# A change to a kernel

A Trainium2 kernel in raw Bass. Each change is traced through the code before it is run; then its result is given, and at the end why.

## The inputs

From the reference program:

~~~python
D_MODEL = 1024
BATCH = 1
SEQ = 512
DEPTH = 2
DEC_BATCH = 1
DEC_SEQ = 256
PAST_LEN = 128
GRID_W = 64
N_BRANCH = 3
BRANCH_WIDTH = D_MODEL // 2
ROPE_THETA = 10000.0
EPS = 1e-6
NEG = -1e30
A_QK_DIM = 64
A_V_DIM = 2 * A_QK_DIM
A_HEADS = BRANCH_WIDTH // A_V_DIM
A_QK_WIDTH = 2 * A_HEADS * A_QK_DIM
Q_BLOCK = 128
B_HEAD_DIM = 64
B_HEADS = BRANCH_WIDTH // B_HEAD_DIM
NA_KH = 8
NA_KW = 16
C_GROUPS = ((128, 1), (512, 4), (2048, 16))
C_HEAD_DIM = 128
C_HEADS_PER_GROUP = BRANCH_WIDTH // C_HEAD_DIM
C_HEADS = len(C_GROUPS) * C_HEADS_PER_GROUP
C_QKV_WIDTH = C_HEADS * C_HEAD_DIM
C_QBLOCK = 64
COL_A_Q = 0
COL_A_K = COL_A_Q + A_QK_WIDTH
COL_A_V = COL_A_K + A_QK_WIDTH
COL_B_Q = COL_A_V + BRANCH_WIDTH
COL_B_K = COL_B_Q + BRANCH_WIDTH
COL_B_V = COL_B_K + BRANCH_WIDTH
COL_C_Q = COL_B_V + BRANCH_WIDTH
COL_C_K = COL_C_Q + C_QKV_WIDTH
COL_C_V = COL_C_K + C_QKV_WIDTH
COL_Z = COL_C_V + C_QKV_WIDTH
COL_G = COL_Z + N_BRANCH * BRANCH_WIDTH
def setup_inputs(seed: int = 0) -> dict:
    key = jax.random.key(seed)
    ks = jax.random.split(key, 22)
    f32 = jnp.float32
    def nrm(k, shape, s):
        return jax.random.normal(k, shape, f32) * s
    def gain(k, shape):
        return 1.0 + 0.02 * jax.random.normal(k, shape, f32)
    return {
        'x_prompt': nrm(ks[0], (BATCH, SEQ, D_MODEL), 1.0),
        'x_sample': nrm(ks[1], (DEC_BATCH, DEC_SEQ, D_MODEL), 1.0),
        'c_prompt': nrm(ks[2], (BATCH, D_MODEL), 1.0),
        'c_sample': nrm(ks[3], (DEC_BATCH, D_MODEL), 1.0),
        'ln_g': gain(ks[4], (DEPTH, D_MODEL)),
        'w_ada': nrm(ks[5], (DEPTH, D_MODEL, 3 * D_MODEL), D_MODEL ** -0.5),
        'b_ada': nrm(ks[6], (DEPTH, 3 * D_MODEL), 0.02),
        'w_in': nrm(ks[7], (DEPTH, D_MODEL, IN_WIDTH), D_MODEL ** -0.5),
        'qn_a': gain(ks[8], (DEPTH, A_QK_DIM)),
        'kn_a': gain(ks[9], (DEPTH, A_QK_DIM)),
        'lam_q1': nrm(ks[10], (DEPTH, A_QK_DIM), 0.1),
        'lam_k1': nrm(ks[11], (DEPTH, A_QK_DIM), 0.1),
        'lam_q2': nrm(ks[12], (DEPTH, A_QK_DIM), 0.1),
        'lam_k2': nrm(ks[13], (DEPTH, A_QK_DIM), 0.1),
        'subln_a': gain(ks[14], (DEPTH, A_V_DIM)),
        'qn_b': gain(ks[15], (DEPTH, B_HEAD_DIM)),
        'kn_b': gain(ks[16], (DEPTH, B_HEAD_DIM)),
        'rpb_b': nrm(ks[17], (DEPTH, B_HEADS, 2 * NA_KH - 1, 2 * NA_KW - 1), 0.1),
        'qn_c': gain(ks[18], (DEPTH, C_HEAD_DIM)),
        'kn_c': gain(ks[19], (DEPTH, C_HEAD_DIM)),
        'w_br': nrm(ks[20], (DEPTH, N_BRANCH, BRANCH_WIDTH, D_MODEL), BRANCH_WIDTH ** -0.5),
        'w_out': nrm(ks[21], (DEPTH, D_MODEL, D_MODEL), D_MODEL ** -0.5),
    }
def setup_inputs(seed=0):
    import zlib
    import numpy as np
    out = dict(_drawn_inputs(seed))
    spreads = {}
    factors = {'ln_g': 6.128,
     'qn_a': 8.0,
     'kn_a': 8.0,
     'lam_q1': 8.0,
     'lam_k1': 8.0,
     'lam_q2': 16.746,
     'lam_k2': 4.44,
     'subln_a': 8.0,
     'qn_b': 8.0,
     'kn_b': 8.0,
     'rpb_b': 8.0,
     'qn_c': 8.0,
     'kn_c': 8.0}
    for name, (base, spread) in spreads.items():
        noise = np.random.default_rng([zlib.crc32(name.encode()), seed]).standard_normal(out[name].shape)
        drawn = base * np.exp(spread * noise) if base else spread * noise
        out[name] = __import__('jax').numpy.asarray(drawn.astype(out[name].dtype))
    for name, factor in factors.items():
        out[name] = (out[name] * factor).astype(out[name].dtype)
    return out
~~~

## The kernel

This version passes the check below. Parts that the changes do not touch are left out, as marked.

~~~python
from contextlib import ExitStack
import math
import numpy as np
import concourse.bass as bass
from concourse import mybir
F32 = mybir.dt.float32
F32R = mybir.dt.float32r
BF16 = mybir.dt.bfloat16
U16 = mybir.dt.uint16
ALU = mybir.AluOpType
ACT = mybir.ActivationFunctionType
AX = mybir.AxisListType
P = 128
D = 1024
DEPTH = 2
SEQ, DEC = 512, 256
TOK = SEQ + DEC
KC = D // P
BW = D // 2
HK = BW // P
TILES = TOK // P
# ... lines 22 to 26 left out
GROUPS = ((0, SEQ // P, SEQ), (SEQ // P, DEC // P, DEC))
COLS = ((0, SEQ), (SEQ, DEC))
HEADS = 4
# ... lines 30 to 55 left out
PLACE = {w: i for i, (_, w, _) in enumerate(PRODUCTS)}
# ... lines 57 to 80 left out
    def head(kind, h, g=0, middle=False):
# ... lines 82 to 101 left out
    for kind in MERGE_ORDER:
# ... lines 103 to 107 left out
LAYER_UNITS = [layer_units(l) for l in range(DEPTH)]
UNITS = [u for units in LAYER_UNITS for u in units]
AT = {u: n for n, u in enumerate(UNITS)}
# ... lines 111 to 136 left out
def normed_in_order(l):
    if l == 0:
        return [(half, k) for k in range(KC) for half in range(2)]
    return [(half, k) for half in range(2) for k in range(KC)]
def opened(u):
    if u[0] == "q":
        _, l, kind, h, g, t = u
# ... lines 144 to 161 left out
def narrow(a):
    return a[1] == "C" and a[3] < GROUPS[0][1]
# ... lines 164 to 174 left out
def steps():
    out = [{} for _ in range(6)]
    for n, a in enumerate(OPENED):
        if a is None:
            continue
        at = [n, n + 1, n + 2] * 2
# ... lines 181 to 187 left out
def turned_events():
    out = []
    for n, u in enumerate(UNITS):
        if n >= 3 and OPENED[n - 3] is not None and by_rows(OPENED[n - 3]):
            out.append(("y", OPENED[n - 3]))
        if n >= 2 and UNITS[n - 2][0] in "qa":
            out.append(("t", UNITS[n - 2]))
    return out
TURNED = turned_events()
def turned_in_narrow(e):
    return e[0] == "y" and narrow(e[1])
TURNED_BEFORE = {e: next((b for b in reversed(TURNED[:n]) if turned_in_narrow(b) == turned_in_narrow(e)), None)
                 for n, e in enumerate(TURNED)}
def pieces_of(u):
    if u[0] == "q":
        return [("q", *u[1:5], half) for half in range(2)]
    if u[0] == "a":
        return [u]
    if u[0] in "sb":
# ... lines 207 to 237 left out
    out, before = {}, 0
# ... lines 239 to 244 left out
        before = max(before + 1, free + 1, AT[LAYER_UNITS[p[1]][0]] + 8, min(free + 3, FIRST_USE[p] - 3))
# ... lines 246 to 258 left out
    def at(self, event):
        return self.sem, self.value[event]
    def inc(self, event):
        assert self.order[self.told] == event, (self.order[self.told], event)
        self.told += 1
        return self.sem, self.unit
def build(nc, x_in, c_in, w, w_gate, w_branch, w_mod, w_first, rows, cols, ada_first, rpb, ident_in, sum_in, rope_a, rope_c, mask_c, mask_s, mask_b, lam_c, y):
    ctx = ExitStack()
    with ctx:
        place = [16512]
        t_at = {}
        def sb(name, shape, dt=F32, offset=None):
            size = int(np.prod(shape[1:])) * (2 if dt == U16 else 4)
            at = place[0] if offset is None else offset
            t = nc.alloc_sbuf_tensor_at(name, shape, dt, offset=at)
            if offset is None:
                place[0] += -(-size // 32) * 32
            t_at[name] = at
            return t
        act_hi = sb("act_hi", [P, KC, TOK], F32R)
        act_lo = sb("act_lo", [P, KC, TOK], F32R)
        normed = sb("normed", [P, KC, TOK], F32, t_at["act_lo"])
        w_hi, w_lo, w_raw, w_ada = [], [], [], []
        for b in range(RING):
            w_hi.append(sb(f"w_hi{b}", [P, PIECE], F32R))
            w_lo.append(sb(f"w_lo{b}", [P, PIECE], F32R))
            w_raw.append(sb(f"w_raw{b}", [P, PIECE], F32, t_at[f"w_lo{b}"]))
            w_ada.append(sb(f"w_ada{b}", [P, KC, ADA], F32, t_at[f"w_hi{b}"]))
        merged = sb("merged", [P, KC, TOK])
        yz_hi = sb("yz_hi", [P, HK, TOK], F32R)
        yz_lo = sb("yz_lo", [P, HK, TOK], F32R)
        y_t = sb("y_t", [P, HK, TOK], F32, t_at["yz_lo"])
        for b, name in enumerate(("yz_hi", "yz_lo"), RING):
            w_hi.append(sb(f"w_hi{b}", [P, PIECE], F32R, t_at[name]))
# ... lines 293 to 298 stand in the diff
        first_at = ([t_at["w_hi2"], t_at["w_hi3"]] + [t_at["yz_hi"] + 4 * KC * 256 * i for i in range(3)]
                    + [t_at["qkv0"]])
        first_slots = (0, 1, 2, 3, 4, 5, 2, 3)
        first_bufs = [sb(f"first_ada{i}", [P, KC, 256], F32, at) for i, at in enumerate(first_at)]
        first_ada = [first_bufs[i] for i in first_slots]
# ... lines 304 to 308 left out
        assert 2 * (256 + 160) + 2048 <= 3 * TOK + 9 * P
        probs = [sb(f"probs{b}", [P, 1024]) for b in range(2)]
        sig = sb("sig", [P, 2, 512], F32, t_at["probs0"])
        prod = sb("prod", [P, 2, 512], F32, t_at["probs1"])
        first_row = sb("first_row", [P, 2, 256], F32, t_at["probs1"] + 4 * 512)
        row_lam = sb("row_lam", [P, 256], F32, t_at["probs0"])
# ... lines 315 to 320 left out
        qk = sb("qk", [P, 256])
# ... lines 322 to 350 left out
        ident = sb("ident", [P, P])
# ... lines 352 to 390 left out
        ps_score = pt("ps_score", 2)
        ps_pt = pt("ps_pt", 2)
        ps_pv = pt("ps_pv", 1)
        ps_tr = pt("ps_tr", 1)
        def sem(name):
            return ctx.enter_context(nc.semaphore(name))
        def tally(name, events, unit=1):
            return Tally(sem(name), events, unit)
# ... lines 399 to 405 left out
        items = [u for u in UNITS if u[0] == "q"]
# ... lines 407 to 429 left out
        y_kept = [tally(f"y_kept{b}", [(l, p) for l in layers for p in range(b, 2 * KC, 3)], unit=16) for b in range(3)]
# ... lines 431 to 450 left out
        xn_ready = tally("xn_ready", [(l, *c) for l in layers for c in normed_in_order(l)])
        hi_ready = tally("hi_ready", [(l, *c) for l in layers for c in normed_in_order(l)])
        lo_ready = tally("lo_ready", [(l, *c) for l in layers for c in normed_in_order(l)])
# ... lines 454 to 460 left out
        sq_ready = tally("sq_ready", items)
        ssq_ready = tally("ssq_ready", [u for u in items if not heads_first(u)])
        ln_ready = tally("ln_ready", items)
        rstd_ready = tally("rstd_ready", items)
        cos_done = tally("cos_done", roped)
        sin_done = tally("sin_done", roped)
        rope_done = tally("rope_done", roped)
        newton_step = tally("newton_step", [(u, n) for u in items for n in range(3)])
# ... lines 469 to 474 stand in the diff
        ntop_ready = tally("ntop_ready", ATT)
        exp_ready = tally("exp_ready", ATT)
        rden_ready = tally("rden_ready", ATT)
        mix_ready = tally("mix_ready", [a for a in ATT if a[1] == "A"])
        weight_ready = tally("weight_ready", [a for a in ATT if not narrow(a)])
# ... lines 480 to 482 left out
        v_moved = tally("v_moved", [(l, h, t) for l in layers for h in range(HEADS) for t in range(4)], unit=16 * 5)
# ... lines 484 to 538 left out
        ROPE = dict(A=(cos_a, 32), C=(cos_c, 64))
        def slot_of(kind, half, k):
            return (k + 1) % KC if half == 0 and kind in "AB" else k
        def move_views(a, spare, n):
            src = a[:, n, 0:SEQ].rearrange("p (x r k) -> p r k x", r=4, k=8) if n < KC else spare
# ... lines 544 to 547 left out
        def out_views(k, dst):
            prompt = merged[:, k, 0:SEQ].rearrange("p (r k x) -> p r k x", r=4, k=8)
            return ((dst[:, 0:SEQ].rearrange("p (x r k) -> p r k x", r=4, k=8), prompt),
                    (dst[:, SEQ:TOK], merged[:, k, SEQ:TOK]))
        def bank_of(u):
            return (AT[u] % 2) * 512
        def made(u, c0, c1):
            bank = bank_of(u)
            return dict(proj=ps_proj, score=ps_score, turned=ps_pt)[bank_key(u)[0]][:, bank + c0:bank + c1]
        def tile_of(kind, h, g, part, t):
            if kind == "C" and g == 2:
                return own_v[:, t % 5, :] if part == 2 else own_qk[:, t % 2, part, :]
            if kind == "B" and h >= 2 and part == 2 and t == 0:
                return own_v[:, h - 1, :]
            b = 2 if kind == "C" and g == 1 else h % 2
            return qkv[b][:, part, t * P:(t + 1) * P]
        def keys_of(kind, t):
            return 256 if kind in "BC" else GROUPS[group_of(t)][2]
        def turned_y(a):
# ... lines 567 to 572 stand in the diff
            if second(a):
                return probs[0][:, 512 * (n // 2) + 256 + n % 2 * P:512 * (n // 2) + 256 + (n % 2 + 1) * P]
            return probs_t[:, n * P:(n + 1) * P]
        def near_blocks(t):
            return (t, t + 1) if t < 3 else (0, 3)
        def bias_part(t):
            return 0 if t < 3 else t - 2
        def blocks(kind, t):
            g0, n, keys = GROUPS[group_of(t)]
            if kind == "A":
                return [(b * P, 0, g0 + b, slice(0, P)) for b in range(n)]
            if kind == "B":
                tiles = near_blocks(t) if t < 4 else (4, 5)
                return [(m * 512 + b * P, 0, vt, slice(64 * m, 64 * m + 64))
                        for m in range(2) for b, vt in enumerate(tiles)]
            return ([(b * P, 0, g0 + b, slice(0, P)) for b in range(2)]
                    + [(256 + (g - 1) * P, g, t, slice(0, P)) for g in (1, 2)])
        def near(n):
            first = AT[LAYER_UNITS[UNITS[n][1]][0]]
# ... lines 592 to 596 left out
        def _(sp):
            rel_base = RPB_ALL - (RPB_PAD + 7 * 31 + 15)
            def load_biases(l, h):
                if h == 0:
                    sp.wait_ge(*xn_ready.at((l, 1, KC - 1)))
                else:
                    sp.wait_ge(*bias_ready.at((l, h - 1, 3)))
                for m in range(2):
                    src = rpb[l, 2 * h + m]
                    sp.dma_start(rel_p[:, m, :], bass.AP(src.tensor, src.offset + (rel_base + 8 - RP),
                                                         [[1, 16], [31, 8], [1, RP]])).then_inc(rel_p_in.sem, 16)
                for m in range(2):
                    src = rpb[l, 2 * h + m]
# ... lines 610 to 613 left out
            def move_values(l, h, t):
                sp.wait_ge(*act_read.at(("q", l, "C", h, 0, t)))
                if h == 0:
                    sp.wait_ge(*pv_ready.at((l, "B", 2, 3)))
# ... lines 618 to 621 left out
            def load_first(k):
                if first_slots[k] in first_slots[:k]:
                    sp.wait_ge(*first_done.at(first_slots.index(first_slots[k])))
                sp.dma_start(first_ada[k][:], w_first[k]).then_inc(first_in[k], 16)
            for k in range(KC):
                sp.dma_start(merged[:, k, :], x_in[:, k, :]).then_inc(x_loaded[k], 16)
            for dst, src in ((ada_b, ada_first), (sums, sum_in)):
                sp.dma_start(dst[:], src).then_inc(first_small_in, 16)
# ... lines 630 to 650 left out
            def load_branch(g):
# ... lines 652 to 656 left out
                sp.dma_start(wb_raw[b][:], w_branch[ALL_GROUPS.index(g)]).then_inc(*wb_in[b].inc(g))
            def load_back(l, kind):
                sp.wait_ge(*proj_ready.at(("b", l, MERGE_ORDER[MERGE_ORDER.index(kind) - 1], SUPER - 1, 3)))
# ... lines 660 to 673 left out
            for p in PIECES:
# ... lines 675 to 684 left out
                if p == PIECES[2]:
                    for k in range(3, KC - 2):
                        load_first(k)
                    for dst, src in ((ident, ident_in), (cos_a, rope_a)):
                        sp.dma_start(dst[:], src).then_inc(consts_in, 16)
# ... lines 690 to 695 left out
                if p == PIECES[4]:
                    for dst, src in ((mb_bits, mask_b), (cos_c, rope_c), (mc_bits, mask_c), (ms_bits, mask_s)):
                        sp.dma_start(dst[:], src).then_inc(later_in, 16)
# ... lines 699 to 716 left out
        def _(pool):
# ... lines 718 to 720 left out
            def biases(l, h):
                for part, last in enumerate((2, 3, 4, 5)):
# ... lines 723 to 726 left out
                    if h > 0:
                        pool.wait_ge(*masked.at((l, "B", h - 1, last)))
# ... lines 729 to 750 left out
        def _(pe):
# ... lines 752 to 758 left out
            def claim(u):
                before = BEFORE_IN_BANK[u]
                if bank_key(u)[0] == "score" and u[1] > 0:
                    pe.wait_ge(*ntop_ready.at((u[1] - 1, "C", HEADS - 1, TILES - 1)))
# ... lines 763 to 862 left out
            def mean_squares(l, half):
                c0, n = COLS[half]
                pe.wait_ge(*sq_added.at((l, last_square(l, half))))
                pe.matmul(ps_pt[:, half * 512:half * 512 + n], ones[:], sq_sum[half][:], start=True, stop=True
                          ).then_inc(*ms_ready.inc((l, half)))
            def scores(a):
                l, kind, h, t = a
                g0, n, _ = GROUPS[group_of(t)]
# ... lines 871 to 876 stand in the diff
                    before = ATT[ATT_AT[a] - 1]
                    pe.wait_ge(*(exp_ready if before[1] == "A" else ntop_ready).at(before))
                if narrow(a):
                    v = qkv[h % 2][:, 1, :]
                    for g in range(3):
                        c0, m = (0, keys) if g == 0 else (keys + (g - 1) * P, P)
                        for i in range(4):
                            k = tile_of("C", h, g, 1, t)
                            if g == 0:
                                k = bass.AP(v.tensor, v.offset + 32 * i,
                                            [v.ap[0], [32 * ((i + 1) % 4 - i), 2], [P, 4], [1, 32]])
                            op = pe.matmul(ps_score[32 * i:32 * i + 32, c0:c0 + m],
                                           tile_of("C", h, g, 0, t)[:, 32 * i:32 * i + 32], k, start=True, stop=True)
                elif kind == "C":
                    for g in range(3):
                        lo, m = (0, keys) if g == 0 else (keys + (g - 1) * P, P)
# ... lines 893 to 907 stand in the diff
                pe.wait_ge(*(exp_ready if narrow(a) else weight_ready).at(a))
                if a[1:] == ("A", 0, 0):
                    pe.wait_ge(*dve_read.at(("q", a[0], "A", 0, 0, TILES - 1)))
                if ATT_AT[a] and not second(a):
                    pe.wait_ge(*pt_act.at(ATT[ATT_AT[a] - 1]))
                for n, (c0, *_rest) in enumerate(blocks(kind, t)):
                    op = pe.transpose(crossed_probs(a)[:, n * P:(n + 1) * P], probs[ATT_AT[a] % 2][:, c0:c0 + P], ident[:])
                op.then_inc(*pt_ready.inc(a))
            def values(a):
# ... lines 917 to 922 left out
                if narrow(a):
                    pe.wait_ge(*v_moved.at((l, h, 3)))
                    for n in range(4):
                        _, g, vt, vc = blk[n]
# ... lines 927 to 933 left out
                if kind == "B":
                    for n in range(2):
                        for m in range(2):
                            _, g, vt, vc = blk[2 * m + n]
# ... lines 938 to 941 left out
                else:
                    for n, (_, g, vt, vc) in enumerate(blk):
# ... lines 944 to 947 left out
            def turn_y(a):
                if TURNED_BEFORE[("y", a)]:
                    pe.wait_ge(*turned_out.at(TURNED_BEFORE[("y", a)]))
                pe.wait_ge(*y_ready.at(a))
                pe.transpose(turned_y(a), y_tok[:], ident[:]).then_inc(*turned_t.inc(("y", a)))
            def turn_unit(u):
                if TURNED_BEFORE[("t", u)]:
                    pe.wait_ge(*turned_out.at(TURNED_BEFORE[("t", u)]))
                if u[0] == "q":
                    pe.wait_ge(*qk_ready.at(u))
                    pe.transpose(ps_tr[:, 0:P], qk[:, 0:P], ident[:])
                    op = pe.transpose(ps_tr[:, P:2 * P], qk[:, P:2 * P], ident[:])
                else:
                    pe.wait_ge(*act_read.at(u))
                    for s in range(3):
                        op = pe.matmul(ps_tr[:, 2 * s:2 * s + 2], mod_row[:, u[2] % 2, s * P:(s + 1) * P], sums[:],
                                       start=True, stop=True)
                op.then_inc(*turned_t.inc(("t", u)))
            pe.wait_ge(ones_set, 3)
            pe.wait_ge(c_ready, 1)
# ... lines 968 to 970 left out
            for n, u in enumerate(UNITS):
                l = u[1]
                a0, a1, a2, a3, u1, u2, u3 = near(n)
                at = n - AT[LAYER_UNITS[l][0]]
# ... lines 975 to 1010 left out
                if u[0] == "q":
                    _, _, kind, h, g, t = u
# ... lines 1013 to 1066 left out
        def _(act):
# ... lines 1068 to 1072 left out
            def high_part(p):
                b, n, c0 = SLOT_OF[p], WIDTH[p[0]], 0
                act.wait_ge(*w_in[b].at(p))
                if p == PIECES[0]:
                    c0 = 384
                    act.activation(w_hi[b][:, 0:c0], w_raw[b][:, 0:c0], ACT.Copy).then_inc(begin_hi_ready, 1)
                act.activation(w_hi[b][:, c0:n], w_raw[b][:, c0:n], ACT.Copy).then_inc(*w_hi_ready.inc(p))
            def squares(l, n):
# ... lines 1081 to 1085 left out
                act.activation(dst, merged[:, f, c0:c0 + m], ACT.Square).then_inc(*sq_all.inc((l, n)))
# ... lines 1087 to 1089 left out
            def copy_first(k):
# ... lines 1091 to 1093 left out
                act.activation(first_row[:, k % 2, :], ps_pv[:, k % 2 * 256:k % 2 * 256 + 256],
                               ACT.Copy).then_inc(*first_copied.inc(k))
# ... lines 1096 to 1103 left out
            def normed_high(l, half, k):
                c0, n = COLS[half]
                at = slot_of("A", half, k)
                act.wait_ge(*xn_ready.at((l, half, k)))
# ... lines 1108 to 1137 left out
                        high_part(PIECES[k - 3])
            def move_high(l, n):
                act.wait_ge(*proj_ready.at(("q", l, "B", 3, 0, 3)))
                if n > 0:
# ... lines 1142 to 1155 stand in the diff
                        act.activation(bass.AP(v.tensor, v.offset, [v.ap[0], [TOK + 16, 2], [1, 112]]), src[:, :, 0:112],
# ... lines 1157 to 1170 stand in the diff
                else:
                    if u[2] >= 2:
                        act.wait_ge(*mod_summed.at((*u[:2], u[2] - 2)))
                    act.activation(mod_new[:, u[2] % 2, :], ps_tr[:, 0:6], ACT.Copy).then_inc(*turned_out.inc(("t", u)))
            def turn_out_y(a):
                l, kind, h, t = a
                act.wait_ge(*turned_t.at(("y", a)))
                if kind == "C":
                    may_store(l, "B")
                dst, src = y_t[:, h, t * P:(t + 1) * P], turned_y(a)
                if kind == "A" and t < 4:
                    v = y_t[:, h, :]
                    dst = bass.AP(v.tensor, v.offset + 4 * t, [v.ap[0], [1, 4], [P, 4], [16, 8]])
                    src = src.rearrange("p (x r k) -> p x r k", x=4, r=4)
                act.activation(dst, src, ACT.Copy,
                               scale=sub_gain[:] if kind == "A" else 1.0).then_inc(*turned_out.inc(("y", a)))
            def may_store(l, kind):
                act.wait_ge(*park_done.at((l, kind)))
            def park(l, kind):
                act.wait_ge(*yz_ready.at(("z", l, kind, 7)))
                act.dma_start(parked[len(PARKED) * l + PARKED.index(kind)], y_t[:]).then_inc(*park_done.inc((l, kind)))
            def take_y(a):
# ... lines 1193 to 1203 left out
                else:
                    act.activation(y_t[:, h, t * P:(t + 1) * P], ps_pv[:, c1:c1 + P], ACT.Copy).then_inc(*y_out.inc(a))
            def take(u):
                bank = bank_of(u)
                act.wait_ge(*proj_ready.at(u))
                if u[0] == "q":
                    _, _, kind, h, g, t = u
                    if heads_first(u):
                        segs = SEGS[kind]
                        d = 256 // segs
                        if items.index(u) >= 2:
                            act.wait_ge(*newton_step.at((items[items.index(u) - 2], 2)))
# ... lines 1216 to 1221 left out
                    if kind == "B" and h >= 2 and t > 0 or (kind, h, g) == ("C", 0, 0) and t >= 4:
                        act.wait_ge(*pv_ready.at((l, "B", h - 2 if kind == "B" else 2, 3 if t < 4 else 5)))
                    dst = v_new[:, t, :] if kind == "C" and g == 0 and t < 4 else tile_of(kind, h, g, 2, t)
                    act.activation(dst, made(u, 256, 384), ACT.Copy).then_inc(*act_read.inc(u))
                elif u[0] == "a":
                    act.activation(mod_row[:, u[2] % 2, :], ps_proj[:, bank:bank + ADA], ACT.Copy).then_inc(*act_read.inc(u))
# ... lines 1228 to 1244 left out
            def copy_probs(a):
# ... lines 1246 to 1249 left out
                if second(a):
                    by_head = [v.rearrange("p (m k) -> p m k", m=2) for v in (probs[0][:], crossed_probs(a))]
                    act.activation(by_head[0][:, :, 256:512], by_head[1], ACT.Copy).then_inc(*pt_act.inc(a))
                else:
                    act.activation(probs_t[:, 0:n], ps_pt[:, 0:n], ACT.Copy).then_inc(*pt_act.inc(a))
            def exps(a):
                kind, t = a[1], a[3]
                n = ATT_AT[a]
                keys = keys_of(kind, t)
# ... lines 1259 to 1264 left out
                else:
                    for m in range(2):
                        dst = pr[:, 512 * m:512 * m + keys]
                        src = ps_score[:, 512 * m:512 * m + keys] if kind == "A" else dst
# ... lines 1269 to 1288 left out
            def load_old(l, p):
                f, half = OUTPUTS[p]
                c0, m = COLS[half]
                if l > 0:
                    act.wait_ge(*y_kept[p % 3].at((l - 1, p)))
# ... lines 1294 to 1312 left out
            def sigmoid(u):
# ... lines 1314 to 1316 left out
                buf = sig_of[block_]
                if block_ == (0, 0):
# ... lines 1319 to 1323 left out
                    src = sum_bank(u)
                else:
                    act.wait_ge(*summed.at((g, {(0, 1): "C12", (1, 1): "C22", (1, 0): "C21"}[block_])))
                    src = buf[:]
                act.activation(buf[:], src, ACT.Sigmoid).then_inc(*gated.inc((g, block_)))
            def s_high(g, c):
# ... lines 1330 to 1333 left out
                act.activation(s_hi[i][:], s_raw[i][:], ACT.Copy).then_inc(*s_hi_ready.inc((g, c)))
            def branch_high(g):
                b = parity(g)
                act.wait_ge(*wb_in[b].at(g))
                act.activation(wb_hi[b][:], wb_raw[b][:], ACT.Copy).then_inc(*wb_hi_ready.inc(g))
            def mix_high(l, m):
# ... lines 1340 to 1342 left out
                else:
                    act.wait_ge(*pv_ready.at((l, "C", HEADS - 1, TILES - 1)))
                act.activation(mixed(m, 0), mix_raw[:, MIXES.index(m)], ACT.Copy).then_inc(*mix_hi_ready.inc((l, m)))
            def back_high(l, kind, k):
                if k % 2 == 0:
                    act.wait_ge(*back_in[k // 2].at((l, kind)))
                act.activation(yz_hi[:, k, :], y_t[:, k, :], ACT.Copy).then_inc(*back_hi.inc((l, kind, k)))
# ... lines 1350 to 1358 left out
            def finish_output(u):
# ... lines 1360 to 1365 left out
                act.dma_start(y[:, f, c0:c0 + m], merged[:, f, c0:c0 + m]).then_inc(*y_kept[p % 3].inc((l, p)))
# ... lines 1367 to 1376 left out
            for n, u in enumerate(UNITS):
                l = u[1]
                a0, a1, a2, a3, u1, u2, u3 = near(n)
# ... lines 1380 to 1457 left out
            for p in range(2 * KC - 3, 2 * KC):
                act.wait_ge(*y_kept[p % 3].at((DEPTH - 1, p)))
        @block.vector
        def _(dve):
# ... lines 1462 to 1489 left out
            def prepare_lambda(l):
# ... lines 1491 to 1501 left out
                dve.tensor_tensor(lam[:, 3:4], lam[:, 2:3], lamrow[:, 0:1], ALU.subtract).then_inc(*lam_ready.inc(l))
# ... lines 1503 to 1531 left out
            def normed_chunk(l, half, k):
# ... lines 1533 to 1535 left out
                dve.scalar_tensor_tensor(out=normed[:, slot_of("A", half, k), c0:c0 + n],
                                         in0=merged[:, k, c0:c0 + n],
                                         scalar=gain[:, k, half:half + 1], in1=rstd_all[:, c0:c0 + n],
                                         op0=ALU.mult, op1=ALU.mult).then_inc(*xn_ready.inc((l, half, k)))
            def normed_low(l, half, k):
# ... lines 1541 to 1543 left out
                dve.scalar_tensor_tensor(out=act_lo[:, at, c0:c0 + n], in0=normed[:, at, c0:c0 + n],
                                         scalar=mod[:, k, half:half + 1],
                                         in1=act_hi[:, at, c0:c0 + n].bitcast(F32), op0=ALU.add,
                                         op1=ALU.subtract).then_inc(*lo_ready.inc((l, half, k)))
# ... lines 1548 to 1589 left out
            def item_begin(u):
                _, _, kind, h, g, t = u
# ... lines 1592 to 1599 left out
                if u != items[0]:
                    dve.wait_ge(*qk_ready.at(items[items.index(u) - 1]))
# ... lines 1602 to 1614 left out
            def item_end(u):
                _, _, kind, h, g, t = u
# ... lines 1617 to 1636 left out
                src = turned if kind in ROPE else gained
                r = bass.AP(y3.tensor, y3.offset, [y3.ap[0], [1, segs], [0, d]])
                if u != items[0]:
                    dve.wait_ge(*turned_t.at(("t", items[items.index(u) - 1])))
# ... lines 1641 to 1646 left out
            def tops(a):
# ... lines 1648 to 1650 left out
                keys = keys_of(kind, t)
# ... lines 1652 to 1656 left out
                dve.wait_ge(*score_ready.at(mate(a)))
# ... lines 1658 to 1687 left out
                src = tp[:, 1:2] if kind == "C" else tp
                dst = ntop[:, n % 4, 0:1] if kind == "C" else ntop[:, n % 4, :]
                dve.tensor_scalar(dst, src, -1.0, None, ALU.mult).then_inc(*ntop_ready.inc(a))
            def divisors(a):
                l, kind, h, t = a
                i = ATT_AT[a]
                keys = keys_of(kind, t)
# ... lines 1695 to 1714 left out
            def scale_y(a):
# ... lines 1716 to 1719 left out
                if narrow(a):
# ... lines 1721 to 1728 left out
            def modulate(u):
                _, l, e = u
                s0 = 3 * e if l == 0 else FIRST + 3 * e
                n = 2 * min(3, 24 - s0)
# ... lines 1733 to 1738 stand in the diff
                c0, m = COLS[i % 2]
                dve.wait_ge(*act_read.at(u))
                if i >= 2:
                    dve.wait_ge(*(yz_lo_ready if u[2] == "C" else yz_ready).at((*u[:3], i - 2)))
                dve.tensor_tensor(prod[:, i % 2, 0:m], ps_proj[:, bank:bank + m], sig[:, i % 2, 0:m], ALU.mult
                                  ).then_inc(*dve_read.inc(u))
                last = (u[1], u[2], i // 2, 3 if i % 2 == 0 else 5)
                if by_rows(last):
                    dve.wait_ge(*turned_out.at(("y", last)))
                else:
                    dve.wait_ge(*y_out.at(last))
# ... lines 1750 to 1756 left out
            def gated_low(u):
# ... lines 1758 to 1760 left out
                dve.tensor_tensor(yz_lo[:, i // 2, c0:c0 + m], prod[:, i % 2, 0:m],
                                  yz_hi[:, i // 2, c0:c0 + m].bitcast(F32), ALU.subtract).then_inc(*yz_lo_ready.inc(u))
            def move_low(l, n):
                dve.wait_ge(*proj_ready.at(("q", l, "B", 3, 0, 3)))
                if n > 0:
                    dve.wait_ge(*lo_moved.at((l, n - 1)))
                dst, src = move_views(act_lo, yz_hi[:, 1, 0:SEQ], n)
                dve.tensor_copy(dst, src).then_inc(*lo_moved.inc((l, n)))
# ... lines 1769 to 1811 left out
            def combine(g, c):
# ... lines 1813 to 1817 left out
                if c == "T1":
                    dve.wait_ge(*quarter_in["W12"].at(g))
                    dve.wait_ge(*quarter_in["W11"].at(g))
                    first, second_ = w12, s_raw[PLACE["W11"]]
                if c == "T2":
                    dve.wait_ge(*quarter_in["W22"].at(g))
                    dve.wait_ge(*combo_ready.at((g, "T1")))
                    first, second_ = s_raw[PLACE["W22"]], s_raw[PLACE["T1"]]
                if c == "T3":
                    first, second_ = s_raw[PLACE["W22"]], w12
                if c == "T4":
                    dve.wait_ge(*quarter_in["W21"].at(g))
                    dve.wait_ge(*combo_ready.at((g, "T2")))
                    first, second_ = s_raw[PLACE["W21"]], s_raw[PLACE["T2"]]
                dve.tensor_tensor(s_raw[PLACE[c]][:], first[:], second_[:], ALU.subtract
                                  ).then_inc(*combo_ready.inc((g, c)))
            def s_low(g, c):
# ... lines 1835 to 1839 left out
                dve.tensor_tensor(s_lo[i][:], s_raw[i][:], s_hi[i][:].bitcast(F32), ALU.subtract
                                  ).then_inc(*s_lo_ready.inc((g, c)))
            def branch_low(g):
                b = parity(g)
                dve.wait_ge(*wb_hi_ready.at(g))
                dve.tensor_tensor(wb_lo[b][:], wb_raw[b][:], wb_hi[b][:].bitcast(F32), ALU.subtract
                                  ).then_inc(*wb_lo_ready.inc(g))
            def mix_piece(l, n, k):
                hi = {x: quadrant(act_hi, x).bitcast(F32)[:, k, :] for x in ("11", "12", "21", "22")}
                lo = {x: quadrant(act_lo, x).bitcast(F32)[:, k, :] for x in ("11", "12", "21", "22")}
                s1, s2, s3, s4 = (mix_raw[:, i, k, :] for i in range(4))
                out, a, b, op = ((s1, hi["21"], hi["22"], ALU.add), (s2, lo["21"], lo["22"], ALU.add), (s1, s1, s2, ALU.add),
                                 (s3, hi["11"], hi["21"], ALU.subtract), (s4, lo["11"], lo["21"], ALU.subtract),
                                 (s3, s3, s4, ALU.add), (s2, s1, hi["11"], ALU.subtract), (s2, s2, lo["11"], ALU.subtract),
                                 (s4, hi["12"], s2, ALU.subtract), (s4, s4, lo["12"], ALU.add))[n]
# ... lines 1855 to 1860 stand in the diff
                        for p in range(2 * KC - 3, 2 * KC):
                            dve.wait_ge(*y_kept[p % 3].at((l - 1, p)))
                dve.tensor_tensor(out, a, b, op).then_inc(*mix_step.inc((l, n, k)))
            def mix_low(l, m):
                dve.wait_ge(*mix_hi_ready.at((l, m)))
                dve.tensor_tensor(mixed(m, 1), mix_raw[:, MIXES.index(m)], mixed(m, 0).bitcast(F32), ALU.subtract
                                  ).then_inc(*mix_lo_ready.inc((l, m)))
            def back_low_part(l, kind, k):
                dve.wait_ge(*back_hi.at((l, kind, k)))
                dve.tensor_tensor(yz_lo[:, k, :], y_t[:, k, :], yz_hi[:, k, :].bitcast(F32), ALU.subtract
                                  ).then_inc(*back_lo.inc((l, kind, k)))
            def out_low(l, k):
                dve.wait_ge(*out_hi_ready.at((l, k)))
                for (dst, src), (hi, _) in zip(out_views(k, out_part(k, 1)), out_views(k, out_part(k, 0))):
                    op = dve.tensor_tensor(dst, src, hi.bitcast(F32), ALU.subtract)
# ... lines 1876 to 1904 left out
            def begin_low_part():
                b, n = SLOT_OF[PIECES[0]], 384
                dve.wait_ge(begin_hi_ready, 1)
                dve.tensor_tensor(w_lo[b][:, 0:n], w_raw[b][:, 0:n], w_hi[b][:, 0:n].bitcast(F32),
                                  ALU.subtract).then_inc(begin_lo_ready, 1)
            def low_columns(p, c0, c1):
                b = SLOT_OF[p]
                dve.wait_ge(*w_hi_ready.at(p))
                return dve.tensor_tensor(w_lo[b][:, c0:c1], w_raw[b][:, c0:c1], w_hi[b][:, c0:c1].bitcast(F32),
                                         ALU.subtract)
# ... lines 1915 to 1918 left out
            for n, u in enumerate(UNITS):
                l = u[1]
                a0, a1, a2, a3, u1, u2, u3 = near(n)
# ... lines 1922 to 1925 left out
                if u == ("q", 0, "B", 0, 0, 0):
                    dve.wait_ge(later_in, 16 * 4)
                if u == ("q", l, "C", 0, 0, 0):
                    for i in MOVES[u[2:]]:
# ... lines 1930 to 1935 stand in the diff
                if u1 is not None and u1[0] == "q":
                    item_begin(u1)
                if u1 is not None and u1[0] == "z":
                    gate(u1)
                if u2 is not None and u2[0] == "z" and u2[2] == "C":
                    gated_low(u2)
                if u1 is not None and u1[0] == "s":
                    add_up(u1)
                if u1 is not None and u1[0] == "b":
                    merge(u1)
                if u[0] in "sb":
# ... lines 1947 to 1949 left out
                    if group_before(g) is None:
# ... lines 1951 to 2017 left out
def _masks():
# ... lines 2019 to 2031 left out
    _, sample = _order()
# ... lines 2033 to 2041 left out
def _strip(m, c0, n=P):
    k = m.shape[0] // P
    return m[:, c0:c0 + n].reshape(k, P, n).transpose(1, 0, 2)
def _ada_groups(w_ada):
# ... lines 2046 to 2051 left out
    first = np.stack([np.concatenate([_strip(w_ada[0], f * P) for f in (k, KC + k)], axis=2) for k in range(KC)])
# ... lines 2053 to 2063 left out
def _weights(w_in, w_br, w_out):
    q0 = dict(A=0, B=1536, C=3072)
    z0, g0 = 7680, 9216
    w = np.zeros((len(STORED), P, PIECE), np.float32)
    for p, at in STORED.items():
        l = p[1]
        if p[0] == "q":
            _, _, kind, h, g, half = p
# ... lines 2072 to 2081 left out
    for n, (l, kind, j) in enumerate(ALL_GROUPS):
# ... lines 2083 to 2129 left out
~~~

## The check

Each version is built for the chip and then run in the instruction-level simulator with its race detector on. The run must end, and the outputs must be finite and agree with the reference within bounds. A version can fail by a data race, a semaphore race, a deadlock, NaN or inf, wrong values, a read of memory that it has not written, or a refusal by the build. The simulator fills memory that was never written with NaN and refuses most reads of bytes that still belong to an earlier tile.

## Change 1, to the kernel above

~~~diff
--- before.py
+++ after.py
@@ -293,6 +293,9 @@
             w_lo.append(sb(f"w_lo{b}", [P, PIECE], F32R, t_at[name] + 4 * PIECE))
             w_raw.append(sb(f"w_raw{b}", [P, PIECE], F32, t_at[name] + 4 * PIECE))
         qkv = [sb(f"qkv{b}", [P, 3, TOK]) for b in range(3)]
+        qkv_hi = [sb(f"qkv_hi{b}", [P, 3, TOK], F32R, t_at[f"qkv{b}"]) for b in range(2)]
+        qk_raw = [sb(f"qk_raw{b}", [P, 2, TOK], F32, t_at["merged"] + 4 * 2 * TOK * b) for b in range(2)]
+        qk_lo = [sb(f"qk_lo{b}", [P, 2, TOK], F32R, t_at["merged"] + 4 * 2 * TOK * b) for b in range(2)]
         own_qk = sb("own_qk", [P, 2, 2, P])
         own_v = sb("own_v", [P, 5, P])
         slot0, slot1, slot2 = (t_at[f"qkv{b}"] for b in range(3))
@@ -469,6 +472,8 @@
         qk_ready = tally("qk_ready", items)
         turned_t = tally("turned_t", TURNED)
         turned_out = tally("turned_out", TURNED)
+        turned_high = tally("turned_high", [u for u in items if u[2] in "AB"])
+        turned_low = tally("turned_low", [u for u in items if u[2] in "AB"])
         score_ready = tally("score_ready", ATT)
         masked = tally("masked", [a for a in ATT if a[1] != "A"])
         top_ready = tally("top_ready", [a for a in ATT if a[1] != "B"])
@@ -567,6 +572,10 @@
             return ps_pt[:, 512:512 + P] if narrow(a) else ps_tr[:, 0:P]
         def score_at(a, m):
             return 512 * m + (256 if second(a) else 0)
+        def query_places(h, t, buf):
+            first, step = (((t - 1) * P + 64, P - 64) if t in (1, 2) else (3 * P, -3 * P) if t == 0 else (2 * P + 64, P))
+            v = buf[:, 0, :]
+            return bass.AP(v.tensor, v.offset + first, [v.ap[0], [step, 2], [1, 64]])
         def crossed_probs(a):
             return ps_pt[:, 512:1024] if second(a) else ps_pt[:, 0:512]
         def probs_block(a, n):
@@ -871,6 +880,8 @@
                 keys = keys_of(kind, t)
                 last = ("q", l, kind, h, 2, t) if kind == "C" else ("q", l, kind, h, 0, g0 + n - 1)
                 pe.wait_ge(*turned_out.at(("t", last)))
+                if kind in "AB":
+                    pe.wait_ge(*turned_low.at(last))
                 if (kind, h, t) == ("A", 0, 0):
                     pe.wait_ge(*dve_read.at(("q", l, "A", 0, 0, JOINT - 1)))
                 if ATT_AT[a] and not second(a):
@@ -893,15 +904,17 @@
                         kk = qkv[h % 2][:, 1, g0 * P:g0 * P + keys] if g == 0 else tile_of("C", h, g, 1, t)
                         op = pe.matmul(ps_score[:, lo:lo + m], tile_of("C", h, g, 0, t), kk, start=True, stop=True)
                 else:
-                    for m in range(2):
-                        rows_ = slice(64 * m, 64 * m + 64)
-                        q, k = qkv[h % 2][rows_, 0, t * P:(t + 1) * P], qkv[h % 2][rows_, 1, g0 * P:g0 * P + keys]
-                        if kind == "B" and t < 4:
-                            v = qkv[h % 2][rows_, 1, :]
-                            b0, b1 = near_blocks(t)
-                            k = bass.AP(v.tensor, v.offset + b0 * P, [v.ap[0], [(b1 - b0) * P, 2], [1, P]])
-                        c0 = score_at(a, m)
-                        op = pe.matmul(ps_score[:, c0:c0 + keys], q, k, start=True, stop=True)
+                    for n, (qp, kp) in enumerate(((0, 0), (0, 1), (1, 0))):
+                        for m in range(2):
+                            rows_ = slice(64 * m, 64 * m + 64)
+                            q = (qkv_hi, qk_lo)[qp][h % 2][rows_, 0, t * P:(t + 1) * P]
+                            k = (qkv_hi, qk_lo)[kp][h % 2][rows_, 1, g0 * P:g0 * P + keys]
+                            if kind == "B" and t < 4:
+                                v = (qkv_hi, qk_lo)[kp][h % 2][rows_, 1, :]
+                                b0, b1 = near_blocks(t)
+                                k = bass.AP(v.tensor, v.offset + b0 * P, [v.ap[0], [(b1 - b0) * P, 2], [1, P]])
+                            c0 = score_at(a, m)
+                            op = pe.matmul(ps_score[:, c0:c0 + keys], q, k, start=n == 0, stop=n == 2)
                 op.then_inc(*score_ready.inc(a))
             def turn_probs(a):
                 kind, t = a[1], a[3]
@@ -1142,14 +1155,36 @@
                     act.wait_ge(*hi_moved.at((l, n - 1)))
                 dst, src = move_views(act_hi, yz_hi[:, 0, 0:SEQ], n)
                 act.activation(dst, src, ACT.Copy).then_inc(*hi_moved.inc((l, n)))
+            def turn_apart(u):
+                _, l, kind, h, _, t = u
+                if (kind, h, t) == ("A", 0, 0):
+                    act.wait_ge(*xn_ready.at((l, *normed_in_order(l)[-1])))
+                    if l > 0:
+                        for p in range(2 * KC - 3, 2 * KC):
+                            act.wait_ge(*y_kept[p % 3].at((l - 1, p)))
+                src = ps_tr[:, 0:256].rearrange("p (a b) -> p a b", a=2)
+                raw, hi = (b[h % 2][:, 0:2, t * P:(t + 1) * P] for b in (qk_raw, qkv_hi))
+                if kind == "B" and t < 4:
+                    act.activation(query_places(h, t, qk_raw[h % 2]), src[:, 0, :].rearrange("p (g j) -> p g j", g=2), ACT.Copy)
+                    act.activation(raw[:, 1, :], src[:, 1, :], ACT.Copy).then_inc(*turned_out.inc(("t", u)))
+                    act.wait_ge(*turned_out.at(("t", u)))
+                    act.activation(query_places(h, t, qkv_hi[h % 2]), query_places(h, t, qk_raw[h % 2]), ACT.Copy)
+                    act.activation(hi[:, 1, :], raw[:, 1, :], ACT.Copy).then_inc(*turned_high.inc(u))
+                    return
+                act.activation(raw, src, ACT.Copy).then_inc(*turned_out.inc(("t", u)))
+                act.wait_ge(*turned_out.at(("t", u)))
+                act.activation(hi, raw, ACT.Copy).then_inc(*turned_high.inc(u))
             def turn_out(u):
                 act.wait_ge(*turned_t.at(("t", u)))
                 if u[0] == "q":
                     _, _, kind, h, g, t = u
-                    if kind == "C" and g == 2:
+                    if kind in "AB":
+                        turn_apart(u)
+                        return
+                    if g == 2:
                         dst = own_qk[:, t % 2, :, :]
                     else:
-                        dst = qkv[2 if kind == "C" and g == 1 else h % 2][:, 0:2, t * P:(t + 1) * P]
+                        dst = qkv[2 if g == 1 else h % 2][:, 0:2, t * P:(t + 1) * P]
                     if kind == "C" and g == 0 and t < 4:
                         v = qkv[h % 2][:, 0, t * P:(t + 1) * P]
                         src = ps_tr[:, 0:256].rearrange("p (a b) -> p a b", a=2)
@@ -1157,14 +1192,6 @@
                                        ACT.Copy)
                         act.activation(bass.AP(v.tensor, v.offset + 112, [v.ap[0], [TOK - 112, 2], [1, 16]]),
                                        src[:, :, 112:P], ACT.Copy).then_inc(*turned_out.inc(("t", u)))
-                        return
-                    if kind == "B" and t < 4:
-                        first, step = (((t - 1) * P + 64, P - 64) if t in (1, 2) else (3 * P, -3 * P) if t == 0
-                                       else (2 * P + 64, P))
-                        v = qkv[h % 2][:, 0, :]
-                        act.activation(bass.AP(v.tensor, v.offset + first, [v.ap[0], [step, 2], [1, 64]]),
-                                       ps_tr[:, 0:P].rearrange("p (g j) -> p g j", g=2), ACT.Copy)
-                        act.activation(dst[:, 1, :], ps_tr[:, P:2 * P], ACT.Copy).then_inc(*turned_out.inc(("t", u)))
                         return
                     act.activation(dst, ps_tr[:, 0:256].rearrange("p (a b) -> p a b", a=2),
                                    ACT.Copy).then_inc(*turned_out.inc(("t", u)))
@@ -1733,6 +1760,15 @@
                 dve.wait_ge(*turned_out.at(("t", u)))
                 dve.tensor_tensor(mod[:].rearrange("p f g -> p (f g)")[:, 2 * s0:2 * s0 + n], mod_new[:, e % 2, 0:n],
                                   col[:, COL_ADA + 2 * s0:COL_ADA + 2 * s0 + n], ALU.add).then_inc(*mod_summed.inc(u))
+            def turn_low(u):
+                _, l, kind, h, _, t = u
+                dve.wait_ge(*turned_high.at(u))
+                raw, hi, lo = (b[h % 2][:, 0:2, t * P:(t + 1) * P] for b in (qk_raw, qkv_hi, qk_lo))
+                if kind == "B" and t < 4:
+                    raw, hi, lo = (query_places(h, t, b[h % 2]) for b in (qk_raw, qkv_hi, qk_lo))
+                    dve.tensor_tensor(lo, raw, hi.bitcast(F32), ALU.subtract)
+                    raw, hi, lo = (b[h % 2][:, 1, t * P:(t + 1) * P] for b in (qk_raw, qkv_hi, qk_lo))
+                dve.tensor_tensor(lo, raw, hi.bitcast(F32), ALU.subtract).then_inc(*turned_low.inc(u))
             def gate(u):
                 i = u[3]
                 bank = bank_of(u)
@@ -1855,6 +1891,7 @@
                 if n > 0:
                     dve.wait_ge(*mix_step.at((l, n - 1, k)))
                 elif k == 0:
+                    dve.wait_ge(*score_ready.at((l, "B", HEADS - 1, TILES - 1)))
                     dve.wait_ge(*hi_moved.at((l, KC)))
                     dve.wait_ge(*lo_moved.at((l, KC)))
                     if l > 0:
@@ -1930,6 +1967,8 @@
                         move_low(l, i)
                 if u3 is not None and u3[0] == "a":
                     modulate(u3)
+                if u3 is not None and u3[0] == "q" and u3[2] in "AB":
+                    turn_low(u3)
                 first_tops = TILES <= n - AT[LAYER_UNITS[l][0]] <= TILES + 1
                 if first_tops and a0 is not None:
                     tops(a0)
~~~

### Trace

1. Hunks in order.
- Allocation: `qkv_hi` (F32R) over `qkv0` and `qkv1`; `qk_raw` and `qk_lo` share one address each inside `merged`.
- Semaphores: `turned_high` and `turned_low`, one event per A or B item.
- `query_places`: the B prompt scatter as a helper.
- PE `scores`: a wait on `turned_low`, then three F32R products per m into `ps_score`.
- ACT: `turn_apart` writes raw, then hi; the A/B path leaves `turn_out`.
- DVE: `turn_low` writes lo; `mix_piece` gains a `score_ready` wait; the loop calls `turn_low(u3)`.

2. Sizes. `[P, 2, TOK]` is 2*768*4 = 6144 bytes, so b = 0 covers bytes 0..6143 of `merged` and b = 1 covers 6144..12287. `merged` holds 8*768*4 = 24576 bytes. `qkv_hi` has the shape of `qkv`. No SBUF is added. The tallies reach 2 layers * 2 kinds * 4 heads * 6 tiles = 96.

3. Is `merged` free when the first raw write comes? In layer 0 it holds x, read by ACT `squares` and by DVE `normed_chunk`. For `("A", 0, 0)` the code has `act.wait_ge(*xn_ready.at((l, *normed_in_order(l)[-1])))`. The last event is (1, 7) in both layers, and `xn_ready` is signalled in that same order, so all sixteen DVE reads are finished. The ACT reads stand earlier, and the same wait covers them: the normed chunks are scaled by `rstd_all`, which is made from those squares. In layer 1 the output DMAs read `merged`; p = 13, 14, 15 map to `y_kept[1]`, `[2]`, `[0]`, the last event of each tally, so earlier DMAs on each are included. Later tiles follow on the same ACT queue.

4. Could that wait block for ever? It asks ACT at the turn of tile 0 for the normed second half. In layer 0 the halves are interleaved, so the projection of tile 0 needs chunk (0, 7), the event just before the last. In layer 1 the second half follows the first. The ACT main loop and the squares' placement are left out, so this is not settled by a line. It stays a small risk.

5. Which writer takes `merged` next? `mix_piece` writes `mix_raw`, and its old `y_kept` wait points to `merged`. The new wait `score_ready.at((l, "B", HEADS - 1, TILES - 1))` stands on the first piece, k == 0 and n == 0. The tally counts ATT in order, so every A and B score has finished reading `qk_lo` by then. Later pieces are later on DVE. Could DVE stop here before it has supplied a B top? The same branch waits for `hi_moved` event KC, the ninth move, and the moves shown are attached to C units; the calls of `mix_piece` are left out.

6. Is the ACT-to-ACT dependency safe? Raw goes out with `.then_inc(*turned_out.inc(("t", u)))`, then `act.wait_ge(*turned_out.at(("t", u)))`, then hi is made. The wait covers the same-engine read after write. For B with t < 4 there are two raw writes and the second carries the increment; ACT is strict FIFO by the Trainium skill's TensorE page, and one datapath finishes them in order. `turned_high` is likewise on the second of two.

7. Does lo overwrite raw too early? `turn_low` begins with `dve.wait_ge(*turned_high.at(u))`, after ACT has read raw for hi. The DVE instruction then writes lo over raw at identical addresses. The overlap hazard of the Trainium skill's VectorE page is for partly overlapping single-source operations in a 2-port mode; `tensor_tensor` has no such mode and the overlap is exact. All three operands start at partition 0 in SBUF, which is legal.

8. The scatter by hand, P = 128. t = 0: first 384, step -384, so 384..447 and 0..63. t = 1: 64..127 and 128..191. t = 2: 192..255 and 256..319. t = 3: 320..383 and 448..511. The union is 0..511 with no repeat. Raw, hi and lo use the same places; keys stay at tile t. For t >= 4 the general branch writes both parts.

9. Does every score read written bytes? For a prompt tile `last` is tile 3 of the head, and for t = 4 or 5 it is tile 5. PE waits `turned_low.at(last)`, which follows `turned_high` and `turned_out` of that unit and all earlier ones. The B key pattern at t = 3 reads blocks 0 and 3, both written.

10. m = 0 writes bank 0 and m = 1 bank 1 of `ps_score`; among these scores each bank meets one row tile. The loop is n outer, m inner, with `start=n == 0` and `stop=n == 2`, so the two open groups lie in different banks. A `second(a)` score starts at column 256 of those banks. Its first matmul clears bits there, but the mate's three products are already issued in order and data is kept. `tops` waits `score_ready.at(mate(a))`, so no reader meets the writer. Widths are at most 512 for A and 256 for B. Both operands are F32R, written as F32R by ACT or DVE.

11. Reuse by head h + 2. The raw write comes where the old write of `qkv[h % 2]` came, and the score increment is now on the third product of m = 1. PE matmuls complete in program order, so the increment covers all reads. The ACT order that separated old scores from the new write also covers `qk_lo`; the exact loop lines are left out. C heads write `qkv` after the same scores.

12. Deadlock between scores and `turn_low`? Take A head 0, assuming its six tiles come first in the layer. Tile 3 is unit 3, turned on PE at trip 6. DVE calls `turn_low(u3)` at trip 6, if u3 is three units back as `TURNED` suggests. `first_tops` covers trips 6 and 7, and `tops(a0)` stands directly below `turn_low`. So at trip 6, lo of tile 3 is issued just before the top that needs its score. At later A heads the same gap of three appears; at B heads it is longer. The other call of `tops` is not printed; one choosing by `first_tops` must stand below its definition, hence below `turn_low`. Before `turn_low` at that trip, printed DVE work is moves and `modulate(u3)`, neither of which waits for the new score.

13. Does ACT make hi in time? The score of trip 6 already needed `turned_out` of unit 3 before its exponentials could run, so ACT turns it before those. Hi is issued directly behind. No cycle appears.

14. Values. The products are hi*hi, hi*lo and lo*hi; only lo*lo is dropped. With large gains on q and k the residual stays far below the score scale, as both residuals are small. No hi-only score remains.

15. Weighing. The riskiest new access is lo in `merged`: closed at the front by the `xn_ready` and `y_kept` waits, and at the back by the `score_ready` wait in `mix_piece`. What remains open is trip order in omitted loops (steps 4, 5, 12), where a deadlock would be the failure. Nothing printed shows one. The forecast is a pass.

Verdict before the run: it passes the check (chance of passing: 80 in 100).

### Result

The version passed the check. It also gave the right result on a Trainium2 chip.

## Why change 1 passed

A near version failed with a data race:

~~~text
PsumBankConflict: PSUM bank conflict (core 0): PE WRITE(ps_tr) and the earlier DVE READ(ps_tr) both use PSUM bank 7, partitions 0-31, and nothing orders them: the earlier instruction is DVE instruction #101 and engine PE is only synchronized with DVE instructions through #100.
Prior Instruction I-23708 : DVE TensorTensor wait:S[turned_out]>=1 out=[dt.float32r@qk_lo0_83_set:[[1536, 128], [768, 2], [1, 128]]] in=[dt.float32@ps_tr_set:[[512, 128], [1, 256]], dt.float32@qkv_hi0_81_set:[[2304, 128], [768, 2], [1, 128]]] op=AluOpType.subtract  update:S[turned_low]++1
[cut]
~~~

From that version to this one (the hunks that bear on the fault; 3 others are left out):

~~~diff
--- before.py
+++ after.py
@@ -295,4 +295,5 @@
         qkv = [sb(f"qkv{b}", [P, 3, TOK]) for b in range(3)]
         qkv_hi = [sb(f"qkv_hi{b}", [P, 3, TOK], F32R, t_at[f"qkv{b}"]) for b in range(2)]
+        qk_raw = [sb(f"qk_raw{b}", [P, 2, TOK], F32, t_at["merged"] + 4 * 2 * TOK * b) for b in range(2)]
         qk_lo = [sb(f"qk_lo{b}", [P, 2, TOK], F32R, t_at["merged"] + 4 * 2 * TOK * b) for b in range(2)]
         own_qk = sb("own_qk", [P, 2, 2, P])
@@ -472,4 +473,5 @@
         turned_t = tally("turned_t", TURNED)
         turned_out = tally("turned_out", TURNED)
+        turned_high = tally("turned_high", [u for u in items if u[2] in "AB"])
         turned_low = tally("turned_low", [u for u in items if u[2] in "AB"])
         score_ready = tally("score_ready", ATT)
@@ -568,10 +570,7 @@
             return 256 if kind in "BC" else GROUPS[group_of(t)][2]
         def turned_y(a):
-            return ps_pt[:, 512:512 + P]
+            return ps_pt[:, 512:512 + P] if narrow(a) else ps_tr[:, 0:P]
         def score_at(a, m):
             return 512 * m + (256 if second(a) else 0)
-        def turned_qk(u):
-            c0 = 256 * (items.index(u) % 2)
-            return ps_tr[:, c0:c0 + 256]
         def query_places(h, t, buf):
             first, step = (((t - 1) * P + 64, P - 64) if t in (1, 2) else (3 * P, -3 * P) if t == 0 else (2 * P + 64, P))
@@ -969,15 +968,8 @@
                     pe.wait_ge(*turned_out.at(TURNED_BEFORE[("t", u)]))
                 if u[0] == "q":
-                    n = items.index(u)
-                    if n >= 2 and items[n - 2][2] in "AB":
-                        pe.wait_ge(*turned_low.at(items[n - 2]))
                     pe.wait_ge(*qk_ready.at(u))
-                    pe.transpose(turned_qk(u)[:, 0:P], qk[:, 0:P], ident[:])
-                    op = pe.transpose(turned_qk(u)[:, P:2 * P], qk[:, P:2 * P], ident[:])
+                    pe.transpose(ps_tr[:, 0:P], qk[:, 0:P], ident[:])
+                    op = pe.transpose(ps_tr[:, P:2 * P], qk[:, P:2 * P], ident[:])
                 else:
-                    n = max(n for n, i in enumerate(items) if AT[i] < AT[u])
-                    for i in items[max(n - 1, 0):n + 1]:
-                        if i[2] in "AB" and ("t", i) in TURNED[:TURNED.index(("t", u))]:
-                            pe.wait_ge(*turned_low.at(i))
                     pe.wait_ge(*act_read.at(u))
                     for s in range(3):
@@ -1164,12 +1156,31 @@
                 dst, src = move_views(act_hi, yz_hi[:, 0, 0:SEQ], n)
                 act.activation(dst, src, ACT.Copy).then_inc(*hi_moved.inc((l, n)))
+            def turn_apart(u):
+                _, l, kind, h, _, t = u
+                if (kind, h, t) == ("A", 0, 0):
+                    act.wait_ge(*xn_ready.at((l, *normed_in_order(l)[-1])))
+                    if l > 0:
+                        for p in range(2 * KC - 3, 2 * KC):
+                            act.wait_ge(*y_kept[p % 3].at((l - 1, p)))
+                src = ps_tr[:, 0:256].rearrange("p (a b) -> p a b", a=2)
+                raw, hi = (b[h % 2][:, 0:2, t * P:(t + 1) * P] for b in (qk_raw, qkv_hi))
+                if kind == "B" and t < 4:
+                    act.activation(query_places(h, t, qk_raw[h % 2]), src[:, 0, :].rearrange("p (g j) -> p g j", g=2), ACT.Copy)
+                    act.activation(raw[:, 1, :], src[:, 1, :], ACT.Copy).then_inc(*turned_out.inc(("t", u)))
+                    act.wait_ge(*turned_out.at(("t", u)))
+                    act.activation(query_places(h, t, qkv_hi[h % 2]), query_places(h, t, qk_raw[h % 2]), ACT.Copy)
+                    act.activation(hi[:, 1, :], raw[:, 1, :], ACT.Copy).then_inc(*turned_high.inc(u))
+                    return
+                act.activation(raw, src, ACT.Copy).then_inc(*turned_out.inc(("t", u)))
+                act.wait_ge(*turned_out.at(("t", u)))
+                act.activation(hi, raw, ACT.Copy).then_inc(*turned_high.inc(u))
             def turn_out(u):
                 act.wait_ge(*turned_t.at(("t", u)))
                 if u[0] == "q":
                     _, _, kind, h, g, t = u
-                    src = turned_qk(u).rearrange("p (a b) -> p a b", a=2)
                     if kind in "AB":
-                        dst = qkv_hi[h % 2][:, 0:2, t * P:(t + 1) * P]
-                    elif g == 2:
+                        turn_apart(u)
+                        return
+                    if g == 2:
                         dst = own_qk[:, t % 2, :, :]
                     else:
@@ -1755,17 +1763,11 @@
             def turn_low(u):
                 _, l, kind, h, _, t = u
-                if l > 0 and (kind, h, t) == ("A", 0, 0):
-                    for p in range(2 * KC - 3, 2 * KC):
-                        dve.wait_ge(*y_kept[p % 3].at((l - 1, p)))
-                dve.wait_ge(*turned_out.at(("t", u)))
-                src = turned_qk(u).rearrange("p (a b) -> p a b", a=2)
-                hi, lo = (b[h % 2][:, 0:2, t * P:(t + 1) * P] for b in (qkv_hi, qk_lo))
+                dve.wait_ge(*turned_high.at(u))
+                raw, hi, lo = (b[h % 2][:, 0:2, t * P:(t + 1) * P] for b in (qk_raw, qkv_hi, qk_lo))
                 if kind == "B" and t < 4:
-                    dve.tensor_tensor(query_places(h, t, qk_lo[h % 2]), src[:, 0, :].rearrange("p (g j) -> p g j", g=2),
-                                      query_places(h, t, qkv_hi[h % 2]).bitcast(F32), ALU.subtract)
-                    dve.tensor_tensor(lo[:, 1, :], src[:, 1, :], hi[:, 1, :].bitcast(F32), ALU.subtract
-                                      ).then_inc(*turned_low.inc(u))
-                    return
-                dve.tensor_tensor(lo, src, hi.bitcast(F32), ALU.subtract).then_inc(*turned_low.inc(u))
+                    raw, hi, lo = (query_places(h, t, b[h % 2]) for b in (qk_raw, qkv_hi, qk_lo))
+                    dve.tensor_tensor(lo, raw, hi.bitcast(F32), ALU.subtract)
+                    raw, hi, lo = (b[h % 2][:, 1, t * P:(t + 1) * P] for b in (qk_raw, qkv_hi, qk_lo))
+                dve.tensor_tensor(lo, raw, hi.bitcast(F32), ALU.subtract).then_inc(*turned_low.inc(u))
             def gate(u):
                 i = u[3]
~~~

The easiest place to break was `ps_tr`, a bank that PE refills at every `TURNED` event except the narrow C outputs, which `turned_y` sends to `ps_pt`. `turn_unit` writes a q item there after `pe.wait_ge(*turned_out.at(TURNED_BEFORE[("t", u)]))`, and `turned_out` counts ACT only. So the printed order is enough only if ACT alone reads the item from that bank. It does: `act.activation(raw, src, ACT.Copy).then_inc(*turned_out.inc(("t", u)))` empties the item into `qk_raw`, and the B branch signals on its second copy. `turn_low` then waits for `turned_high` and subtracts with SBUF operands only.

In the near version `turn_low` took `src` from `turned_qk(u)`, so DVE read `ps_tr` after `turned_out`. Its two halves of 256 columns lie in one bank, and PE waited for `turned_low` of `items[n - 2]` only, not of the item just before. The message names DVE #101, a subtract reading `ps_tr`, against a PE write to bank 7 ordered only through #100. The PE instruction is not printed; it is likely the next item's transpose.

The message gives the rule, and the Trainium skill's PSUM page agrees: engines must be ordered by bank and quadrant, so disjoint columns do not help. The new lo overwrites raw in SBUF, which `dve.wait_ge(*turned_high.at(u))` orders after ACT's read.

The trace in hindsight. The forecast was right. Steps 6 and 7 decided it by following raw, hi and lo through their waits, and steps 3 and 5 closed the reuse of `merged`. The trace's PSUM step covered `ps_score` only; it did not ask who reads `ps_tr` before PE refills it, which is where the near version failed.

Step 3 is false in "the last event of each tally": the `y_kept` tallies span both layers, so (0, 15) is the 6th of 12 events on `y_kept[0]`, and (0, 13) and (0, 14) are each the 5th of 10. They are the last of layer 0, and the wait still suffices.

Steps 4, 5, 11 and 12 rested partly on left-out loop lines. The pass settles their deadlock and ordering doubts in the simulator; the chip run gave the right result.

To carry over. When a split into high and low parts gives a second engine the residual to compute, check whether it reads the PSUM bank and quadrant that PE refills next; the refill must be ordered after every other engine's read there, and if one reader first copies the data to SBUF for the others, that copy is the read the refill must still be ordered after.
